# A change to a kernel

A Trainium2 kernel in raw Bass. Each change is traced through the code before it is run; then its result is given, and at the end why.

## The inputs

From the reference program:

~~~python
D_MODEL = 1024
BATCH = 1
SEQ = 256
DEPTH = 2
DEC_BATCH = 8
DEC_SEQ = 4
PAST_LEN = 1024
PAGE_SIZE = 128
HEAD_DIM = 64
N_HEADS = D_MODEL // HEAD_DIM
H_SB = N_HEADS // 2
H_MOBA = N_HEADS - H_SB
MOBA_BLOCK = 256
MOBA_TOPK = 3
NSA_HQ = N_HEADS
NSA_HKV = 4
NSA_GROUP = NSA_HQ // NSA_HKV
CMP_BLOCK = 32
CMP_STRIDE = 16
CMP_HIDDEN = 256
SLC_BLOCK = 64
SLC_TOPK = 16
WINDOW = 512
D_FF = ((8 * D_MODEL + 3 * 256 - 1) // (3 * 256)) * 256
ROPE_THETA = 10000.0
NORM_EPS = 1e-6
SB_QBLOCK = 128
GATHER_QBLOCK = 16
N_EVEN = (DEPTH + 1) // 2
N_ODD = DEPTH // 2
EVEN_IN = 3 * N_HEADS * HEAD_DIM
ODD_IN = NSA_HQ * HEAD_DIM + 6 * NSA_HKV * HEAD_DIM + 3 * NSA_HQ
NEG_BIG = -1e30
FORCE_SCORE = 1e9
kernel_name = 'hybrid_stickbreak_moba_nsa_step'
_drawn_inputs = setup_inputs
def setup_inputs(seed: int = 0) -> dict:
    key = jax.random.key(seed)
    ks = jax.random.split(key, 24)
    n_pages = PAST_LEN // PAGE_SIZE
    n_pool = (5 * DEC_BATCH * n_pages + 3) // 4
    win_eff = min(WINDOW, PAST_LEN)
    f32 = jnp.float32
    def nrm(k, shape, scale=1.0):
        return jax.random.normal(k, shape, f32) * scale
    def gain(k, shape):
        return 1.0 + 0.02 * jax.random.normal(k, shape, f32)
    page_table = jax.random.permutation(ks[0], n_pool)[:DEC_BATCH * n_pages].reshape(DEC_BATCH, n_pages).astype(jnp.int32)
    return {
        'x_prompt': nrm(ks[1], (BATCH, SEQ, D_MODEL)),
        'x_sample': nrm(ks[2], (DEC_BATCH, DEC_SEQ, D_MODEL)),
        'cache_kv0': nrm(ks[3], (N_EVEN, n_pool, PAGE_SIZE, 2, N_HEADS, HEAD_DIM)),
        'cache_kv1': nrm(ks[4], (N_ODD, n_pool, PAGE_SIZE, 4, NSA_HKV, HEAD_DIM)),
        'state_win': nrm(ks[5], (N_ODD, DEC_BATCH, win_eff, 2, NSA_HKV, HEAD_DIM)),
        'page_table': page_table,
        'g_mix0': gain(ks[6], (N_EVEN, D_MODEL)),
        'w_in0': nrm(ks[7], (N_EVEN, D_MODEL, EVEN_IN), D_MODEL ** -0.5),
        'g_q0': gain(ks[8], (N_EVEN, HEAD_DIM)),
        'g_k0': gain(ks[9], (N_EVEN, HEAD_DIM)),
        'w_out0': nrm(ks[10], (N_EVEN, N_HEADS * HEAD_DIM, D_MODEL), (N_HEADS * HEAD_DIM) ** -0.5),
        'g_mix1': gain(ks[11], (N_ODD, D_MODEL)),
        'w_in1': nrm(ks[12], (N_ODD, D_MODEL, ODD_IN), D_MODEL ** -0.5),
        'g_q1': gain(ks[13], (N_ODD, HEAD_DIM)),
        'g_k1': gain(ks[14], (N_ODD, 3, HEAD_DIM)),
        'cmp_pe': nrm(ks[15], (N_ODD, 2, CMP_BLOCK, HEAD_DIM), 0.1),
        'cmp_w1': nrm(ks[16], (N_ODD, 2, CMP_BLOCK * HEAD_DIM, CMP_HIDDEN), (CMP_BLOCK * HEAD_DIM) ** -0.5),
        'cmp_w2': nrm(ks[17], (N_ODD, 2, CMP_HIDDEN, HEAD_DIM), CMP_HIDDEN ** -0.5),
        'w_out1': nrm(ks[18], (N_ODD, NSA_HQ * HEAD_DIM, D_MODEL), (NSA_HQ * HEAD_DIM) ** -0.5),
        'g_ffn': gain(ks[19], (DEPTH, D_MODEL)),
        'w_gu': nrm(ks[20], (DEPTH, D_MODEL, 2 * D_FF), D_MODEL ** -0.5),
        'w_down': nrm(ks[21], (DEPTH, D_FF, D_MODEL), D_FF ** -0.5),
    }
def setup_inputs(seed=0):
    import zlib
    import numpy as np
    out = dict(_drawn_inputs(seed))
    spreads = {}
    factors = {'g_mix0': 2.722,
     'g_q0': 8.0,
     'g_k0': 5.224,
     'g_mix1': 2.819,
     'g_q1': 8.0,
     'g_k1': 4.141,
     'g_ffn': 2.985,
     'cmp_pe': 4.449}
    for name, (base, spread) in spreads.items():
        noise = np.random.default_rng([zlib.crc32(name.encode()), seed]).standard_normal(out[name].shape)
        drawn = base * np.exp(spread * noise) if base else spread * noise
        out[name] = __import__('jax').numpy.asarray(drawn.astype(out[name].dtype))
    for name, factor in factors.items():
        out[name] = (out[name] * factor).astype(out[name].dtype)
    return out
~~~

## The kernel

This version passes the check below. Parts that the changes do not touch are left out, as marked.

~~~python
from contextlib import ExitStack
import concourse.bass as bass
from concourse import mybir
import numpy as np
F32 = mybir.dt.float32
I32 = mybir.dt.int32
ALU = mybir.AluOpType
ACT = mybir.ActivationFunctionType
AX = mybir.AxisListType.X
P = 128
D = 1024
KD = D // P
TP, NB, NQ = 256, 8, 4
TS = NB * NQ
T = TP + TS
PAST, PAGE = 1024, 128
NPG = PAST // PAGE
HD, NH, NKV = 64, 16, 4
DFF = 2816
FT = DFF // P
# ... lines 21 to 23 left out
KVW = NKV * HD
WIN = 512
NWB = WIN // P
NCS = PAST // 16 - 1
NCP = TP // 16 - 1
CH = 256
# ... lines 30 to 50 left out
    half = HD // 2
# ... lines 52 to 75 left out
    at, off = 0, {}
    for name, a in c.items():
        off[name] = (at, a.shape[1])
        at += a.shape[1]
    return np.ascontiguousarray(np.concatenate(list(c.values()), 1).astype(np.float32)), off
def trunk(nc, off, x_prompt, x_sample, cache_kv0, cache_kv1, state_win, page_table, w_in0, w_out0, w_in1, w_out1,
# ... lines 82 to 84 left out
    with ctx:
        def sb(name, cols, dt=F32, rows=P):
            return ctx.enter_context(nc.sbuf_tensor(name, [rows, cols], dt))
        def sem(name):
            return ctx.enter_context(nc.semaphore(name))
        hT = sb("hT", KD * T)[:].rearrange("p (k t) -> p k t", t=T)
        xT = sb("xT", KD * T)[:].rearrange("p (k t) -> p k t", t=T)
        oT = xT
# ... lines 93 to 99 stand in the diff
        big = sb("big", 2 * 8 * 512)
        KT = big[:].rearrange("p (b i n) -> p b i n", b=2, i=8)
# ... lines 102 to 104 left out
        R = sb("rows", 4 * RW)[:].rearrange("p (r n) -> p r n", r=4)
        pq = sb("pq", 2944)
        qb0 = pq[:, 0:2048].rearrange("p (b i c) -> p b i c", b=NB, i=8)
# ... lines 108 to 115 stand in the diff
        vcp = sb("vcp", KVW)
        w2 = sb("w2", 4 * HD)[:].rearrange("p (k h n) -> p k h n", k=2, h=2)
        ct = sb("ct", sum(n for _, n in off.values()))
        gc = sb("gc", 4 * KD)
        gr = sb("gr", 6 * HD)
        pec = sb("pec", 32)
# ... lines 122 to 128 stand in the diff
        gp = sb("gp", NH * 6)[:].rearrange("p (h n) -> p h n", h=NH)
        gs = sb("gs", 12)[:].rearrange("p (g n) -> p g n", g=4)
        st = sb("st", 96)
        osm = sb("osm", 2 * HD)[:].rearrange("p (b n) -> p b n", b=2)
        ps = [ctx.enter_context(nc.psum_tensor(f"ps{i}", [P, 512], F32)) for i in range(8)]
        def C(name, a=0, b=None, rows=P):
            o, n = off[name]
            return ct[0:rows, o + a:o + (n if b is None else b)]
        zero = C("causal", P, P + 1)
        ident = C("ident")
        def rep(ap, axis, n):
            a = ap.unsqueeze(axis)
# ... lines 141 to 147 stand in the diff
        n_ps = [sem(f"meansq{i}") for i in range(4)]
        n_rc = [sem(f"recip{i}") for i in range(4)]
        n_rs = [sem(f"rstd{i}") for i in range(4)]
        n_x = [sem(f"normed{i}") for i in range(4)]
        L2 = range(2)
        in_p, in_e, in_q = ([sem(f"{n}{i}") for i in L2] for n in ("in_done", "in_kept", "in_sample_kept"))
        q_rc, q_rs, q_d = [sem(f"qk_recip{i}") for i in L2], [sem(f"qk_rstd{i}") for i in L2], [sem(f"roped{i}") for i in L2]
        t_p, t_e = [sem(f"qk_turned{i}") for i in L2], [sem(f"qk_kept{i}") for i in L2]
        a_s, a_g, a_m = [sem(f"pscores{i}") for i in L2], sem("psigmoids"), [sem(f"pmax{i}") for i in L2]
        a_e, a_w, a_t = [sem(f"pexp{i}") for i in L2], [sem(f"pweights{i}") for i in L2], [sem(f"pturned{i}") for i in L2]
        a_te, a_pv, a_oe = [sem(f"pkept{i}") for i in L2], [sem(f"pvdone{i}") for i in L2], [sem(f"pokept{i}") for i in L2]
        qb_z, qb_d = [sem(f"qb_zero{i}") for i in L2], [sem(f"qb_ready{i}") for i in L2]
        k_p, k_a, k_d = ([sem(f"{n}{i}") for i in range(3)] for n in ("k_turned", "k_kept_act", "k_kept_dve"))
        k_s, k_n = [sem(f"dscores{i}") for i in L2], [sem(f"dnew{i}") for i in L2]
        r_sg, r_ps = sem("dsigmoids"), [sem(f"scores_read{i}") for i in L2]
        r_m, r_e = [sem(f"dmax{i}") for i in L2], [sem(f"dexp{i}") for i in L2]
        r_w, r_t, r_te = [sem(f"dweights{i}") for i in L2], [sem(f"dturned{i}") for i in L2], [sem(f"dkept{i}") for i in L2]
        v_c, v_x = [sem(f"pv_chunk{i}") for i in L2], [sem(f"heads_picked{i}") for i in L2]
        v_t, v_e = [sem(f"o_turned{i}") for i in L2], [sem(f"o_kept{i}") for i in L2]
        i_m, i_e, i_w, i_p = sem("cmp_max"), sem("cmp_exp"), sem("cmp_probs"), sem("importance")
        i_r = sem("importance_read")
        c_b, c_be, c_h, c_he, c_w, c_we = (sem(n) for n in ("cmp_bias", "cmp_bias_kept", "cmp_hidden", "cmp_silu", "cmp_out", "cmp_kept"))
        p_h, p_he, p_w, p_we = (sem(n) for n in ("pcmp_hidden", "pcmp_silu", "pcmp_out", "pcmp_kept"))
        g_s, g_d, g_l, g_p = sem("gates_done"), sem("gates_stored"), sem("gates_rows"), sem("gates_prompt")
        o_p, o_e = [sem(f"out_done{i}") for i in L2], [sem(f"out_added{i}") for i in L2]
# ... lines 173 to 179 stand in the diff
                 [(0, 0, 8, 2), (1, 512, 8, 2), (2, NQ1, 4, 3), (3, NQ1 + 2 * KVW, 4, 4), (4, NQ1 + 4 * KVW, 4, 5)])
        def full_chunks(l, pos):
# ... lines 182 to 184 left out
        w1_h = cmp_w1[0].rearrange("k (i p) n -> p k i n", p=P)
        plan = []
        def slot_view(s, a, b, **kw):
# ... lines 188 to 209 stand in the diff
            plan.append((("w1", k), p_h, 2 * (k + 1)))
        order = [("k1", 0), ("k1", 1)]
# ... lines 212 to 214 left out
            order += [("v1", 2 * g), ("v1", 2 * g + 1)]
        for kind, b in order:
# ... lines 217 to 223 stand in the diff
            s = i % SLOTS
            fill[s] += 16 * n_dmas(e[0])
            place[e[0]], landed[e[0]] = s, fill[s]
        def take(eng, *name):
            s = place[name]
            eng.wait_ge(s_slot[s], landed[name])
            return ring[:, s, :]
# ... lines 231 to 245 stand in the diff
                                             max_val=cache_kv0.shape[1] - 1), 1)
# ... lines 247 to 257 stand in the diff
                    sp.wait_ge(freed, value)
# ... lines 259 to 295 left out
                for dst, src in jobs:
                    if isinstance(src, tuple):
                        c, b, pg, part = src
                        src = c[page(b, pg), :, part, :].rearrange("g s n -> (g s) n")
                    sp.dma_start(dst, src).then_inc(s_slot[s], 16)
        @block.tensor
        def _(pe):
            mm = nc.tensor.matmul
# ... lines 304 to 310 stand in the diff
                        last = turn(ps[2 * t + j][:, i * P:i * P + WT[t]],
                                    proj[0:WT[t], t, (4 * j + i) * P:(4 * j + i + 1) * P], WT[t])
                    last.then_inc(x_t, 1)
            def mean_rows(i):
                pe.wait_ge(n_sq[i], KD)
# ... lines 316 to 351 left out
            def turn_qk(l, lo, hi):
# ... lines 353 to 357 left out
                for i in range(lo, hi):
# ... lines 359 to 362 left out
                    for j, a in enumerate(cols):
                        last = turn(ps[i % 6][:, j * P:j * P + WT[t]], proj[0:WT[t], t, a:a + P], WT[t])
                    last.then_inc(t_p[l], 1)
# ... lines 366 to 373 stand in the diff
                    mm(ps[h % 2][:, P:3 * P], q[:, P:2 * P], k[:, 0:2 * P], start=True, stop=True).then_inc(a_s[0], 1)
                def turn_w(h):
                    pe.wait_ge(a_w[0], h + 1)
# ... lines 377 to 381 left out
                def values(h):
# ... lines 383 to 387 left out
                    mm(o, proj[:, 0, v:v + HD], pair_first(PTp[:, h % 2, 0:384]), start=True, stop=False)
                    mm(o[:, P:2 * P], proj[:, 1, v:v + HD], PTp[:, h % 2, 256:384], start=False, stop=True).then_inc(a_pv[0], 1)
# ... lines 390 to 399 stand in the diff
                return x[:, 0:256]
            def decode_k0():
                pe.wait_ge(qb_d[0], 1)
                for cc in range(17):
                    if cc < 16:
                        src = take(pe, "k0", cc // 2, cc % 2)
# ... lines 406 to 431 left out
            def turn_o(l, i):
                pe.wait_ge(v_x[l], i + 1)
                if i >= 1:
                    pe.wait_ge(v_e[l], i)
# ... lines 436 to 474 stand in the diff
                    for j in range(4):
# ... lines 476 to 481 left out
            def ffn(l):
# ... lines 483 to 498 left out
                for n in range(8):
                    cg, kh = n // 2, n % 2
                    src = take(pe, "down", l, n)[:, 0:11 * 256].rearrange("p (k n) -> p k n", k=11)
                    if cg >= 2 and kh == 0:
                        pe.wait_ge(d_e[l], 2 * (cg - 1))
                    for j in range(2):
                        for k in range(11):
# ... lines 506 to 564 stand in the diff
                    for hf in range(2):
# ... lines 566 to 570 left out
                hv = hidp.rearrange("p j (h n) -> p j h n", h=NKV)
# ... lines 572 to 580 left out
            def prompt1():
                def scores(h):
                    if h >= 2:
                        pe.wait_ge(a_m[1], h - 1)
                    hb, kv = 64 * (h % 2), h // 4
                    q = qT[hb:hb + 64, h // 2, :]
                    A, B = ps[2 * (h % 2)], ps[2 * (h % 2) + 1]
                    for br, bank in ((0, A), (1, B)):
                        k = kT[hb:hb + 64, 4 * br + kv, :]
                        mm(bank[:, 0:P], q[:, 0:P], k[:, 0:P], start=True, stop=True)
                        mm(bank[:, P:3 * P], q[:, P:2 * P], k[:, 0:2 * P], start=True, stop=True)
                    for t in range(2):
                        last = mm(A[:, 384 + t * NCP:384 + (t + 1) * NCP], q[:, t * P:(t + 1) * P], kcp[hb:hb + 64, kv, :],
                                  start=True, stop=True)
                    last.then_inc(a_s[1], 1)
# ... lines 596 to 606 left out
                def values(h):
# ... lines 608 to 614 left out
                    for br in range(2):
                        v = NQ1 + (3 + 2 * br) * KVW + kv * HD
                        mm(o, proj[:, 0, v:v + HD], X[:, br * 384:br * 384 + 256], start=False, stop=False)
                        last = mm(o[:, P:2 * P], proj[:, 1, v:v + HD], X[:, br * 384 + 256:br * 384 + 384], start=False, stop=br == 1)
                    last.then_inc(a_pv[1], 1)
# ... lines 620 to 629 stand in the diff
                if g >= 1:
                    pe.wait_ge(r_ps[1], g)
                for b2 in range(2):
                    b = 2 * g + b2
                    lo = 64 * b2
# ... lines 635 to 665 left out
            def decode_v1(g):
# ... lines 667 to 684 left out
                for b2 in range(2):
# ... lines 686 to 696 left out
                    mm(o, PT1[0:NCS, 14, lo:lo + 64], vc[0:NCS, b, :], start=False, stop=True).then_inc(v_c[1], 1)
# ... lines 698 to 700 left out
            pe.wait_ge(q_d[0], 6)
# ... lines 702 to 715 stand in the diff
            turn_qk(1, 0, 6)
# ... lines 717 to 742 left out
        def _(act):
            f = nc.scalar.activation
            def copy(out, in_):
                return f(out, in_, ACT.Copy)
# ... lines 747 to 855 left out
            def rows0(g):
                act.wait_ge(k_s[0], 64 * (g + 1))
                act.wait_ge(k_n[0], 4 * (g + 1))
                if g:
                    act.wait_ge(r_t[0], 6 * g)
                for row, s in ((0, SC), (1, -SC)):
                    for j in range(2):
                        f(R[:, row, j * 512:(j + 1) * 512], ps[j][:, :], ACT.Sigmoid, scale=s)
                    last = f(R[:, row, PAST:PAST + TS], ps[4][:, 0:32], ACT.Sigmoid, scale=s)
                last.then_inc(r_sg, 1)
                act.wait_ge(r_m[0], g + 1)
                f(R[:, 3, 0:PAST + TS], R[:, 3, 0:PAST + TS], ACT.Exp, scale=SC, bias=st[:, 40:41],
                  accum_out=st[:, 41:42]).then_inc(r_e[0], 1)
            def keep_o(l, i):
                act.wait_ge(v_t[l], i + 1)
                for b2 in range(2):
                    v = ps[4][0:64, P + 64 * b2:P + 64 * b2 + 64].rearrange("p (i e q) -> p i e q", e=2, q=NQ)
                    c = TP + (2 * i + b2) * NQ
                    for e in range(2):
                        last = copy(oT[e * 64:e * 64 + 64, :, c:c + NQ], v[:, :, e, :])
                last.then_inc(v_e[l], 1)
            def keep_p0(g):
# ... lines 878 to 884 stand in the diff
                        last = copy(PT0[0:TS, y, 8, :], v[0:TS, 0, :])
                    last.then_inc(r_te[0], 1)
            def ffn(l):
                act.wait_ge(n_rc[2 * l + 1], 1)
                f(rst, R[:, 3, T:2 * T], ACT.Sqrt).then_inc(n_rs[2 * l + 1], 1)
                for j in range(FT):
                    a = (j % 2) * T
                    act.wait_ge(u_g[l], j + 1)
# ... lines 893 to 920 stand in the diff
                    W, b = R[:, h % 3, :], 24 * (h % 3)
# ... lines 922 to 962 left out
            def keep_p1(g):
                for i in range(4):
# ... lines 965 to 968 left out
                    else:
# ... lines 970 to 976 stand in the diff
            prompt0()
# ... lines 978 to 993 stand in the diff
                last = f(gates[0:WT[t], t, :], proj[0:WT[t], t, N1 - 48:N1], ACT.Sigmoid)
            last.then_inc(g_s, 1)
            for j in range(4):
                act.wait_ge(p_h, j + 1)
                f(hidp[:, j, :], ps[j][:, 0:NKV * NCP], ACT.Silu, bias=cb[:, j:j + 1]).then_inc(p_he, 1)
# ... lines 999 to 1027 left out
        def _(dve):
            v = nc.vector
            chained = [0]
            def link(ins):
                chained[0] += 1
                ins.then_inc(ch, 1)
                dve.wait_ge(ch, chained[0])
# ... lines 1035 to 1163 left out
            def pick(l, i):
                H = (8, NKV)[l]
                dve.wait_ge(v_c[l], (4 * (i + 1), 2 * (i + 1))[l])
                if i >= 2:
                    dve.wait_ge(v_t[l], i - 1)
                A = R[:, 2, 512:512 + H * HD]
                link(tt(A.rearrange("p (h d) -> p h d", h=H), ps[5][:, 0:H * HD].rearrange("p (h d) -> p h d", h=H),
                        rep(C(f"head{l}"), 2, HD), ALU.mult))
                v.reduce_sum(osm[:, i % 2, :], A.rearrange("p (h d) -> p d h", h=H), AX).then_inc(v_x[l], 1)
# ... lines 1173 to 1176 left out
            def ffn(l):
                norm_cols(2 * l + 1)
                for j in range(FT):
                    a = (j % 2) * T
                    dve.wait_ge(u_p[l], j + 1)
                    if j >= 2:
                        dve.wait_ge(u_a[l], j - 1)
# ... lines 1184 to 1228 stand in the diff
                v.tensor_copy(vcp[0:NCP, :], ps[4][0:NCP, 0:KVW]).then_inc(p_we, 1)
                dve.wait_ge(g_s, 1)
# ... lines 1231 to 1256 left out
                def second(h):
                    W, b, parts = views(h)
                    dve.wait_ge(a_e[1], h + 1)
                    link(v.reciprocal(st[:, b + 18:b + 24], st[:, b + 12:b + 18]))
                    link(tt(st[:, b + 18:b + 24], st[:, b + 18:b + 24], gp[:, h, :], ALU.mult))
                    for x, lo, hi, step in parts:
                        last = tt(x, x, rep(st[:, b + 18 + lo:b + 18 + hi:step], 2, x.shape[2]), ALU.mult)
                    last.then_inc(a_w[1], 1)
# ... lines 1265 to 1291 left out
            def rows1(g):
# ... lines 1293 to 1313 left out
                ts(st[:, 56:58], st[:, 48:50], -SC, None, ALU.mult).then_inc(r_m[1], 1)
                dve.wait_ge(r_e[1], g + 1)
                link(v.reciprocal(st[:, 48:50], st[:, 58:60]))
# ... lines 1317 to 1338 stand in the diff
            dve.wait_ge(g_l, 64)
# ... lines 1340 to 1351 left out
        def _(pool):
# ... lines 1353 to 1387 left out
            for p in range(8):
                for e in range(2):
                    h = 2 * (p % 4) + e
# ... lines 1391 to 1396 stand in the diff
            nc.gpsimd.memset(pq[:, 0:1024], 0.0).then_inc(qb_z[1], 1)
# ... lines 1398 to 1438 left out
def kernel(**inputs):
# ... lines 1440 to 1442 left out
    table, off = constants()
# ... lines 1444 to 1451 left out
    args = [nc.dram_tensor("in_" + n, a.shape, mybir.dt.from_np(a.dtype), kind="ExternalInput").ap() for n, a in arrays.items()]
    args += [nc.dram_tensor(f"out_{i}", s, F32, kind="ExternalOutput").ap() for i, s in enumerate(_OUTS)]
    args.append(nc.dram_tensor("gate_scratch", (NB, NH, NQ, 3), F32, kind="Internal").ap())
# ... lines 1455 to 1457 left out
~~~

## The check

Each version is built for the chip and then run in the instruction-level simulator with its race detector on. The run must end, and the outputs must be finite and agree with the reference within bounds. A version can fail by a data race, a semaphore race, a deadlock, NaN or inf, wrong values, a read of memory that it has not written, or a refusal by the build. The simulator fills memory that was never written with NaN and refuses most reads of bytes that still belong to an earlier tile.

## Change 1, to the kernel above

~~~diff
--- before.py
+++ after.py
@@ -93,7 +93,10 @@
         ring = sb("ring", SLOTS * SLOTW)[:].rearrange("p (s n) -> p s n", s=SLOTS)
         proj_t = sb("proj", 3 * N0)
         proj = proj_t[:].rearrange("p (t n) -> p t n", t=3)
-        w1r = proj_t[:, 0:2 * 16 * CH].rearrange("p (k i n) -> p k i n", k=2, i=16)
+        def w1r(k, i):
+            m = 16 * k + i
+            t, c = (m // 8, m % 8) if m < 24 else ((m - 24) // 4, 8 + m % 4)
+            return proj[:, t, c * CH:(c + 1) * CH]
         qT = sb("qT", KD * T)[:].rearrange("p (k t) -> p k t", t=T)
         kT = sb("kT", KD * T)[:].rearrange("p (k t) -> p k t", t=T)
         x2T, sqT = qT, kT
@@ -108,8 +111,9 @@
         PT0 = pq[:, 0:2304].rearrange("p (y c n) -> p y c n", y=2, c=9)
         qb1 = pq[:, 0:1024].rearrange("p (b i c) -> p b i c", b=NB, i=2)
         PT1 = pq[:, 1024:2944].rearrange("p (j n) -> p j n", j=15)
-        hid = pq[:, 1024:1024 + 4 * 252].rearrange("p (j n) -> p j n", j=4)
-        hidp = pq[:, 1024:1024 + 4 * 60].rearrange("p (j n) -> p j n", j=4)
+        pew = pq[:, 2304:2304 + 2 * CH]
+        hid = pq[:, 2304:2304 + 2 * 252].rearrange("p (j n) -> p j n", j=2)
+        hidp = pq[:, 2304:2304 + 4 * 60].rearrange("p (j n) -> p j n", j=4)
         kc = sb("kc", NB * 2 * NCS)[:].rearrange("p (b i n) -> p b i n", b=NB, i=2)
         vc = sb("vc", NB * KVW)[:].rearrange("p (b n) -> p b n", b=NB)
         kcp = sb("kcp", NKV * NCP)[:].rearrange("p (h n) -> p h n", h=NKV)
@@ -122,7 +126,8 @@
         cb = sb("cb", 4)
         rt = sb("rt", 3)
         rst = R[:, 3, 0:T]
-        smp = sb("smp", 2 * P)[:].rearrange("p (b n) -> p b n", b=2)
+        smp_t = sb("smp", 2 * P)
+        smp = smp_t[:].rearrange("p (b n) -> p b n", b=2)
         pages = sb("pages", NB * NPG, I32, 1)
         ss = sb("ss", 3 * 28)[:].rearrange("p (t n) -> p t n", t=3)
         gates = sb("gates", 3 * 48)[:].rearrange("p (t n) -> p t n", t=3)
@@ -141,7 +146,7 @@
             shape = list(a.shape)
             shape[axis] = n
             return a.broadcast_to(shape)
-        s_page, s_x, s_const, s_kv, s_out, s_w1 = (sem(n) for n in ("s_page", "s_x", "s_const", "s_kv", "s_out", "s_w1"))
+        s_page, s_x, s_first, s_const, s_kv, s_out, s_w1 = (sem(n) for n in ("s_page", "s_x", "s_first", "s_const", "s_kv", "s_out", "s_w1"))
         s_slot = [sem(f"s_slot{i}") for i in range(SLOTS)]
         x_t, x_e, y_t, y_e = sem("x_turned"), sem("x_kept"), sem("y_turned"), sem("y_kept")
         n_sq = [sem(f"squares{i}") for i in range(4)]
@@ -173,7 +178,7 @@
         u_p, u_g, u_u, u_a, u_e = ([sem(f"{n}{i}") for i in L2] for n in ("gu_done", "g_scaled", "u_scaled", "silu_done", "act_kept"))
         c_a = sem("pe_times_w1")
         d_p, d_e = [sem(f"down_done{i}") for i in L2], [sem(f"down_added{i}") for i in L2]
-        ch = sem("vector_chain")
+        ch, pch = sem("vector_chain"), sem("pool_chain")
         nin = [[min(512, n - c) for c in range(0, n, 512)] for n in (N0, N1)]
         IN_ORDER = ([1, 3, 0, 2, 4, 5], [0, 1, 2, 3, 5, 4])
         ROPED = ([(1, 512, 8, 0), (3, 1536, 8, 1)],
@@ -188,22 +193,40 @@
             return ring[:, s, a:b]
         for i, n in enumerate(IN_ORDER[0]):
             plan.append((("in", 0, n), in_p[0], 3 * (i + 1)))
+        plan.insert(1, (("late",), None, 0))
         for cc in range(16):
             plan.append((("k0", cc // 2, cc % 2), k_p[0], 8 * (cc + 1)))
-        for cc in range(16):
-            plan.append((("v0", cc // 2, cc % 2), v_c[0], cc + 1))
+            if cc in (2, 3):
+                plan.append((("w1r", cc - 2), None, 0))
+        steps, nc_steps = [], 0
+        for b in range(NB):
+            if b % 4 == 0:
+                steps.append(("turn", b // 4))
+            for half in range(2):
+                steps.append(("v", b, half))
+                if b >= 1:
+                    for _ in range(4):
+                        steps.append(("c", nc_steps))
+                        nc_steps += 1
+            if b % 2 == 1:
+                steps.append(("pick", b // 2))
+                if b >= 3:
+                    steps.append(("back", b // 2 - 1))
+        steps += [("c", n) for n in range(nc_steps, 8 * (NB + 1))]
+        steps.append(("back", 3))
+        for step in steps:
+            if step[0] == "v":
+                plan.append((("v0", step[1], step[2]), v_c[0], 2 * step[1] + step[2] + 1))
+            elif step[0] == "c" and step[1] % 8 == 0 and step[1] // 8 < NB:
+                plan.append((("cmp", step[1] // 8), k_p[1], step[1] + 8))
         def ffn_plan(l):
             for n in range(2):
                 plan.append((("out", l, n), o_p[l], 4 * (n + 1)))
             for n in range(FT // 2):
                 plan.append((("gu", l, n), u_p[l], 2 * (n + 1)))
-                if l == 0 and n == 4:
-                    plan.append((("w1r",), None, 0))
             for n in range(8):
                 plan.append((("down", l, n), d_p[l], n + 1))
         ffn_plan(0)
-        for b in range(NB):
-            plan.append((("cmp", b), k_p[1], 8 * (b + 1)))
         for i, n in enumerate(IN_ORDER[1]):
             plan.append((("in", 1, n), in_p[1], 3 * (i + 1)))
         for k in range(2):
@@ -217,7 +240,7 @@
             plan.append(((kind, b),) + ((k_p[2], 6 * (b + 1)) if kind == "k1" else (v_c[1], b + 1)))
         ffn_plan(1)
         place, landed, fill = {}, {}, [0] * SLOTS
-        ringed = [e for e in plan if e[0] != ("w1r",)]
+        ringed = [e for e in plan if e[2]]
         def n_dmas(name):
             return {"k0": 4, "v0": 4, "gu": 2, "cmp": NPG, "k1": NPG + 1, "v1": NPG + 1}.get(name[0], 1)
         for i, e in enumerate(ringed):
@@ -231,15 +254,18 @@
         block = ctx.enter_context(nc.Block())
         @block.sync
         def _(sp):
-            sp.dma_start(pages[:], page_table.rearrange("b n -> (b n)").unsqueeze(0)).then_inc(s_page, 16)
-            sp.dma_start(ct[:], consts).then_inc(s_const, 16)
+            n_first = off["group"][0]
+            sp.dma_start(ct[:, 0:n_first], consts[:, 0:n_first]).then_inc(s_first, 16)
             for t in range(2):
                 sp.dma_start(proj[:, t, 0:D], x_prompt[0, t * P:(t + 1) * P, :]).then_inc(s_x, 16)
             sp.dma_start(proj[0:TS, 2, 0:D], x_sample.rearrange("b q d -> (b q) d")).then_inc(s_x, 16)
-            sp.dma_start(gc[:], gcol).then_inc(s_const, 16)
-            sp.dma_start(gr[:], grow).then_inc(s_const, 16)
-            sp.dma_start(pec[:], pecol).then_inc(s_const, 16)
-            sp.dma_start(w2[:, :, :, :], cmp_w2[0].rearrange("k (h p) n -> p k h n", p=P)).then_inc(s_const, 16)
+            sp.dma_start(gc[:], gcol).then_inc(s_first, 16)
+            sp.dma_start(pages[:], page_table.rearrange("b n -> (b n)").unsqueeze(0)).then_inc(s_page, 16)
+            def late_constants():
+                sp.dma_start(ct[:, n_first:], consts[:, n_first:]).then_inc(s_const, 16)
+                sp.dma_start(gr[:], grow).then_inc(s_const, 16)
+                sp.dma_start(pec[:], pecol).then_inc(s_const, 16)
+                sp.dma_start(w2[:, :, :, :], cmp_w2[0].rearrange("k (h p) n -> p k h n", p=P)).then_inc(s_const, 16)
             sp.wait_ge(s_page, 16)
             def page(b, pg):
                 return bass.ds(sp.value_load(pages[0:1, b * NPG + pg:b * NPG + pg + 1], min_val=0,
@@ -247,11 +273,21 @@
             i = 0
             for name, _, _ in plan:
                 kind = name[0]
+                if kind == "late":
+                    late_constants()
+                    continue
                 if kind == "w1r":
-                    sp.wait_ge(o_p[0], 1)
-                    sp.wait_ge(s_kv, 48)
-                    sp.dma_start(w1r[:, 0], w1_h[:, 0]).then_inc(s_w1, 16)
-                    sp.dma_start(w1r[:, 1], w1_h[:, 1]).then_inc(s_w1, 16)
+                    if name[1] == 0:
+                        sp.wait_ge(t_p[0], 12)
+                        sp.wait_ge(s_kv, 48)
+                        for t in range(3):
+                            sp.dma_start(proj[:, t, 0:8 * CH].rearrange("p (i n) -> p i n", n=CH),
+                                         w1_h[:, t // 2, 8 * (t % 2):8 * (t % 2) + 8, :]).then_inc(s_w1, 16)
+                    else:
+                        sp.wait_ge(a_pv[0], NH)
+                        for t in range(2):
+                            sp.dma_start(proj[:, t, 8 * CH:12 * CH].rearrange("p (i n) -> p i n", n=CH),
+                                         w1_h[:, 1, 8 + 4 * t:12 + 4 * t, :]).then_inc(s_w1, 16)
                     continue
                 if i >= SLOTS:
                     _, freed, value = ringed[i - SLOTS]
@@ -304,7 +340,7 @@
             def turn(out, in_, rows=P):
                 return nc.tensor.transpose(out, in_, C("ident", 0, rows, rows))
             pe.wait_ge(s_x, 48)
-            pe.wait_ge(s_const, 80)
+            pe.wait_ge(s_first, 32)
             for t in range(3):
                 for j in range(2):
                     for i in range(4):
@@ -366,8 +402,10 @@
                 pe.wait_ge(t_e[l], hi)
             def prompt0():
                 def scores(h):
-                    if h >= 2:
-                        pe.wait_ge(a_w[0], h - 1)
+                    if h >= 10:
+                        pe.wait_ge(a_m[0], h - 9)
+                    elif h >= 2:
+                        pe.wait_ge(a_g, h - 1)
                     hb = 64 * (h % 2)
                     q, k = qT[hb:hb + 64, h // 2, :], kT[hb:hb + 64, h // 2, :]
                     mm(ps[h % 2][:, 0:P], q[:, 0:P], k[:, 0:P], start=True, stop=True)
@@ -390,10 +428,10 @@
                 scores(0)
                 scores(1)
                 for h in range(NH + 1):
+                    if h + 2 < NH:
+                        scores(h + 2)
                     if h < NH:
                         turn_w(h)
-                    if h + 2 < NH:
-                        scores(h + 2)
                     if h >= 1:
                         values(h - 1)
             def pair_first(x):
@@ -436,39 +474,35 @@
                 if l == 1:
                     pe.wait_ge(i_r, min(i + 3, 4))
                 turn(ps[4][0:64, P:2 * P], osm[:, i % 2, :]).then_inc(v_t[l], 1)
-            def decode_v0(g):
+            def turn_weights0(g):
                 pe.wait_ge(r_w[0], 2 * (g + 1))
                 for i in range(6):
                     y, c0 = i // 3, 4 * (i % 3)
                     n = g * 6 + i
-                    if n >= 2:
-                        pe.wait_ge(r_te[0], n - 1)
+                    if n >= 1:
+                        pe.wait_ge(r_te[0], n)
                     for c in range(c0, min(c0 + 4, 9)):
                         w = P if c < 8 else TS
-                        last = turn(ps[6 + i % 2][0:w, (c - c0) * P:(c - c0 + 1) * P], R[:, 3 * y, c * P:c * P + w])
+                        last = turn(ps[7][0:w, (c - c0) * P:(c - c0 + 1) * P], R[:, 3 * y, c * P:c * P + w])
                     last.then_inc(r_t[0], 1)
                 pe.wait_ge(r_te[0], 6 * (g + 1))
-                for bl in range(4):
-                    b = 4 * g + bl
-                    n = b // 2
-                    if bl % 2 == 0 and n >= 1:
-                        pe.wait_ge(v_x[0], n)
-                    for half in range(2):
-                        src = take(pe, "v0", b, half)
-                        for r in range(4):
-                            c = half * 4 + r
-                            for y in range(2):
-                                lo = (bl % 2) * 64 + y * 32
-                                last = mm(ps[5][lo:lo + 32, :], PT0[:, y, c, 32 * bl:32 * bl + 32],
-                                          src[:, r * D + y * 512:r * D + (y + 1) * 512], start=c == 0, stop=False)
-                        if half == 1:
-                            for y in range(2):
-                                lo = (bl % 2) * 64 + y * 32
-                                last = mm(ps[5][lo:lo + 32, :], PT0[0:TS, y, 8, 32 * bl:32 * bl + 32],
-                                          proj[0:TS, 2, 2 * D + y * 512:2 * D + (y + 1) * 512], start=False, stop=True)
-                        last.then_inc(v_c[0], 1)
-                    if bl % 2 == 1 and n >= 1:
-                        turn_o(0, n - 1)
+            def values0(b, half):
+                bl = b % 4
+                if b % 2 == 0 and half == 0 and b >= 2:
+                    pe.wait_ge(v_x[0], b // 2)
+                src = take(pe, "v0", b, half)
+                for r in range(4):
+                    c = half * 4 + r
+                    for y in range(2):
+                        lo = (bl % 2) * 64 + y * 32
+                        last = mm(ps[5][lo:lo + 32, :], PT0[:, y, c, 32 * bl:32 * bl + 32],
+                                  src[:, r * D + y * 512:r * D + (y + 1) * 512], start=c == 0, stop=False)
+                if half == 1:
+                    for y in range(2):
+                        lo = (bl % 2) * 64 + y * 32
+                        last = mm(ps[5][lo:lo + 32, :], PT0[0:TS, y, 8, 32 * bl:32 * bl + 32],
+                                  proj[0:TS, 2, 2 * D + y * 512:2 * D + (y + 1) * 512], start=False, stop=True)
+                last.then_inc(v_c[0], 1)
             def project_out(l):
                 for n in range(2):
                     src = take(pe, "out", l, n).rearrange("p (k n) -> p k n", k=8)
@@ -506,59 +540,66 @@
                             last = mm(ps[(cg % 2) * 2 + j][:, 0:T], src[:, k, j * P:(j + 1) * P], actT[:, kh * 11 + k, :],
                                       start=kh == 0 and k == 0, stop=kh == 1 and k == 10)
                     last.then_inc(d_p[l], 1)
-            def compress_cache():
-                pe.wait_ge(s_w1, 32)
-                pe.wait_ge(d_e[0], KD)
-                pe.wait_ge(c_a, 1)
-                for j in range(4):
-                    last = mm(ps[4][:, j:j + 1], R[:, 0, j * P:(j + 1) * P], C("mean", 0, 1), start=True, stop=True)
-                last.then_inc(c_b, 1)
-                def second(b):
-                    pe.wait_ge(c_he, 4 * (b + 1))
-                    if b >= 1:
-                        pe.wait_ge(c_we, b)
-                    else:
-                        pe.wait_ge(c_be, 1)
-                    hv = hid.rearrange("p j (h n) -> p j h n", h=NKV)
-                    for par in range(2):
-                        for kp in range(2):
-                            for hf in range(2):
-                                mm(ps[5][par * 64:par * 64 + 64, kp * NCS:(kp + 1) * NCS], w2[:, 0, hf, :], hv[:, hf, 2 * kp + par, :],
-                                   start=hf == 0, stop=hf == 1)
-                    for h in range(NKV):
+            def second_k(b):
+                pe.wait_ge(c_he, 4 * b + 2)
+                if b >= 1:
+                    pe.wait_ge(c_we, 2 * b)
+                for par in range(2):
+                    for kp in range(2):
                         for hf in range(2):
-                            last = mm(ps[4][0:NCS, h * HD:(h + 1) * HD], hv[:, 2 + hf, h, :], w2[:, 1, hf, :],
-                                      start=hf == 0, stop=hf == 1)
-                    last.then_inc(c_w, 1)
-                for bb in range(NB + 1):
-                    if bb < NB:
-                        src = take(pe, "cmp", bb)
-                    if bb >= 1:
+                            h = 2 * kp + par
+                            last = mm(ps[6][par * 64:par * 64 + 64, kp * NCS:(kp + 1) * NCS], w2[:, 0, hf, :],
+                                      hid[:, hf, h * NCS:(h + 1) * NCS], start=hf == 0, stop=hf == 1)
+                last.then_inc(c_w, 1)
+            def second_v(b):
+                pe.wait_ge(c_he, 4 * b + 4)
+                pe.wait_ge(c_we, 2 * b + 1)
+                for h in range(NKV):
+                    for hf in range(2):
+                        last = mm(ps[6][0:NCS, P + h * HD:P + (h + 1) * HD], hid[:, hf, h * NCS:(h + 1) * NCS], w2[:, 1, hf, :],
+                                  start=hf == 0, stop=hf == 1)
+                last.then_inc(c_w, 1)
+            cmp_src = [None]
+            def compress(n):
+                bb, i = n // 8, n % 8
+                if n == 0:
+                    pe.wait_ge(r_ps[0], 2)
+                    pe.wait_ge(r_sg, 2)
+                    pe.wait_ge(c_a, 1)
+                    for j in range(4):
+                        last = mm(ps[0][:, j:j + 1], pew[:, j * P:(j + 1) * P], C("mean", 0, 1), start=True, stop=True)
+                    last.then_inc(c_b, 1)
+                    pe.wait_ge(c_be, 1)
+                if bb < NB:
+                    if i == 0:
+                        cmp_src[0] = take(pe, "cmp", bb)
+                    if n >= 2:
+                        pe.wait_ge((k_a, k_d)[n % 2][1], n // 2)
+                    for r in range(4):
+                        a = (4 * (i % 2) + r) * 512 + (i // 2) * P
+                        last = turn(ps[2 + n % 2][:, r * P:(r + 1) * P], cmp_src[0][:, a:a + P])
+                    last.then_inc(k_p[1], 1)
+                if bb >= 1:
+                    b, j = bb - 1, i // 2
+                    if i == 0:
                         pe.wait_ge(k_a[1], 4 * bb)
                         pe.wait_ge(k_d[1], 4 * bb)
-                    for i in range(8):
-                        if bb < NB:
-                            n = bb * 8 + i
-                            if n >= 2:
-                                pe.wait_ge((k_a, k_d)[n % 2][1], n // 2)
-                            for r in range(4):
-                                a = (4 * (i % 2) + r) * 512 + (i // 2) * P
-                                last = turn(ps[6 + n % 2][:, r * P:(r + 1) * P], src[:, a:a + P])
-                            last.then_inc(k_p[1], 1)
-                        if bb >= 1:
-                            b, j = bb - 1, i // 2
-                            if b >= 1 and i == 1:
-                                second(b - 1)
-                            if i % 2 == 0 and b >= 1:
-                                pe.wait_ge(c_he, 4 * (b - 1) + j + 1)
-                            for o in range(8 * (i % 2), 8 * (i % 2) + 8):
-                                last = mm(ps[j][:, 0:NKV * NCS], w1r[:, j // 2, o, (j % 2) * P:(j % 2 + 1) * P],
-                                          KT[:, b % 2, (j // 2) * 4:(j // 2) * 4 + 4, o:o + 8 * (NCS - 1) + 1:8],
-                                          start=o == 0, stop=o == 15)
-                            if i % 2 == 1:
-                                last.then_inc(c_h, 1)
-                second(NB - 1)
-                pe.wait_ge(c_we, NB)
+                        if b == 0:
+                            pe.wait_ge(s_w1, 80)
+                    if i % 2 == 0 and 4 * b + j >= 2:
+                        pe.wait_ge(c_he, 4 * b + j - 1)
+                    for o in range(8 * (i % 2), 8 * (i % 2) + 8):
+                        last = mm(ps[j % 2][:, 0:NKV * NCS], w1r(j // 2, o)[:, (j % 2) * P:(j % 2 + 1) * P],
+                                  KT[:, b % 2, (j // 2) * 4:(j // 2) * 4 + 4, o:o + 8 * (NCS - 1) + 1:8],
+                                  start=o == 0, stop=o == 15)
+                    if i % 2 == 1:
+                        last.then_inc(c_h, 1)
+                    if i == 4:
+                        second_k(b)
+                    if i == 0 and b >= 1:
+                        second_v(b - 1)
+                    if n == 8 * (NB + 1) - 1:
+                        second_v(b)
             def compress_prompt():
                 for k in range(2):
                     src = take(pe, "w1", k).rearrange("p (i n) -> p i n", i=16)
@@ -620,10 +661,10 @@
                 scores(0)
                 scores(1)
                 for h in range(NH + 1):
+                    if h + 2 < NH:
+                        scores(h + 2)
                     if h < NH:
                         turn_w(h)
-                    if h + 2 < NH:
-                        scores(h + 2)
                     if h >= 1:
                         values(h - 1)
             def decode_k1(g):
@@ -702,14 +743,20 @@
             turn_qk(0, 0, 12)
             prompt0()
             decode_k0()
-            for g in range(2):
-                decode_v0(g)
-            turn_o(0, 3)
+            for step in steps:
+                if step[0] == "turn":
+                    turn_weights0(step[1])
+                elif step[0] == "v":
+                    values0(*step[1:])
+                elif step[0] == "back":
+                    turn_o(0, step[1])
+                elif step[0] == "c":
+                    compress(step[1])
             pe.wait_ge(a_oe[0], 8)
             pe.wait_ge(v_e[0], 4)
+            pe.wait_ge(c_we, 2 * NB)
             project_out(0)
             ffn(0)
-            compress_cache()
             project_in(1)
             pe.wait_ge(in_e[1], 3 * len(nin[1]))
             pe.wait_ge(q_d[1], 6)
@@ -878,7 +925,7 @@
                 for i in range(6):
                     y, c0 = i // 3, 4 * (i % 3)
                     act.wait_ge(r_t[0], g * 6 + i + 1)
-                    v = ps[6 + i % 2][:, :].rearrange("p (c n) -> p c n", c=4)
+                    v = ps[7][:, :].rearrange("p (c n) -> p c n", c=4)
                     if i % 3 < 2:
                         last = copy(PT0[:, y, c0:c0 + 4, :], v)
                     else:
@@ -893,28 +940,23 @@
                     if j >= 2:
                         act.wait_ge(u_e[l], j - 1)
                     f(R[:, 1, a:a + T], R[:, 0, a:a + T], ACT.Silu).then_inc(u_a[l], 1)
-            def compress_cache():
-                act.wait_ge(c_be, 1)
-                for bb in range(NB + 1):
-                    for i in range(8):
-                        if bb < NB and i % 2 == 0:
-                            act.wait_ge(k_p[1], bb * 8 + i + 1)
-                            if bb >= 2:
-                                act.wait_ge(c_h, 4 * (bb - 1))
-                            keep_pairs(f, copy, bb, i, ps[6]).then_inc(k_a[1], 1)
-                        if bb >= 1 and i % 2 == 1:
-                            b, j = bb - 1, i // 2
-                            act.wait_ge(c_h, 4 * b + j + 1)
-                            if b >= 1:
-                                act.wait_ge(c_w, b)
-                            f(hid[:, j, :], ps[j][:, 0:NKV * NCS], ACT.Silu, bias=cb[:, j:j + 1]).then_inc(c_he, 1)
-            def keep_pairs(f_, cp, bb, i, bank):
-                blk = i // 2
-                for e in range(2):
-                    for par in range(2):
-                        last = cp(KT[par * 64:par * 64 + 64, bb % 2, 2 * blk + e, (i % 2) * 256:(i % 2) * 256 + 256],
-                                  bank[e * 64:e * 64 + 64, par::2])
-                return last
+            def compress(n):
+                bb, i = n // 8, n % 8
+                if bb < NB and i % 2 == 0:
+                    act.wait_ge(k_p[1], n + 1)
+                    if bb >= 2:
+                        act.wait_ge(c_h, 4 * (bb - 1))
+                    for e in range(2):
+                        for par in range(2):
+                            last = copy(KT[par * 64:par * 64 + 64, bb % 2, i + e, 0:256], ps[2][e * 64:e * 64 + 64, par::2])
+                    last.then_inc(k_a[1], 1)
+                if bb >= 1 and i % 2 == 1:
+                    b, j = bb - 1, i // 2
+                    act.wait_ge(c_be, 1)
+                    act.wait_ge(c_h, 4 * b + j + 1)
+                    if j >= 2 or b >= 1:
+                        act.wait_ge(c_w, 2 * b + j // 2)
+                    f(hid[:, j % 2, :], ps[j % 2][:, 0:NKV * NCS], ACT.Silu, bias=cb[:, j:j + 1]).then_inc(c_he, 1)
             def prompt1():
                 def probs(h):
                     act.wait_ge(a_m[1], h + 1)
@@ -970,7 +1012,6 @@
                         copy(PT1[0:TS, 12:14, :], v[0:TS, 0:2, :])
                         last = copy(PT1[0:NCS, 14, :], v[0:NCS, 2, :])
                     last.then_inc(r_te[1], 1)
-            act.wait_ge(s_const, 80)
             squares(0, x_e)
             project_in(0)
             keep_qk(0, 0, 12)
@@ -978,16 +1019,18 @@
             keep_k0(0)
             rows0(0)
             keep_k0(1)
-            keep_p0(0)
-            rows0(1)
-            keep_o(0, 0)
-            keep_p0(1)
-            for i in range(1, 4):
-                keep_o(0, i)
+            for step in steps:
+                if step[0] == "turn":
+                    keep_p0(step[1])
+                    if step[1] == 0:
+                        rows0(1)
+                elif step[0] == "back":
+                    keep_o(0, step[1])
+                elif step[0] == "c":
+                    compress(step[1])
             squares(1, o_e[0])
             ffn(0)
             squares(2, d_e[0])
-            compress_cache()
             project_in(1)
             keep_qk(1, 0, 8)
             for t in range(3):
@@ -1184,45 +1227,32 @@
                         dve.wait_ge(u_e[l], j - 1)
                     tt(R[:, 0, a:a + T], ps[2 * (j % 3)][:, 0:T], rst, ALU.mult).then_inc(u_g[l], 1)
                     tt(R[:, 2, a:a + T], ps[2 * (j % 3) + 1][:, 0:T], rst, ALU.mult).then_inc(u_u[l], 1)
-                if l == 0:
-                    dve.wait_ge(u_a[l], FT)
-                    dve.wait_ge(s_w1, 32)
-                    for i in range(16):
-                        for k in range(2):
-                            acc, w, s_ = R[:, 0, k * CH:(k + 1) * CH], w1r[:, k, i, :], pec[:, k * 16 + i:k * 16 + i + 1]
-                            if i == 0:
-                                last = ts(acc, w, s_, None, ALU.mult)
-                            else:
-                                last = v.scalar_tensor_tensor(acc, w, s_, acc, ALU.mult, ALU.add)
-                        if i < 15:
-                            link(last)
-                    last.then_inc(c_a, 1)
                 for i in range(KD):
                     cg, j = i // 2, i % 2
                     dve.wait_ge(d_p[l], 2 * (cg + 1))
                     tt(hT[:, i, :], hT[:, i, :], ps[(cg % 2) * 2 + j][:, 0:T], ALU.add).then_inc(d_e[l], 1)
-            def compress_cache():
-                dve.wait_ge(c_b, 1)
-                ts(cb[:, :], ps[4][:, 0:4], float(D), None, ALU.mult).then_inc(c_be, 1)
-                def keep_second(b):
-                    dve.wait_ge(c_w, b + 1)
-                    v.tensor_copy(kc[:, b, :, :], ps[5][:, 0:2 * NCS].rearrange("p (i n) -> p i n", i=2))
-                    v.tensor_copy(vc[0:NCS, b, :], ps[4][0:NCS, 0:KVW]).then_inc(c_we, 1)
-                for bb in range(NB + 1):
-                    for i in range(1, 8, 2):
-                        if bb < NB:
-                            dve.wait_ge(k_p[1], bb * 8 + i + 1)
-                            if bb >= 2:
-                                dve.wait_ge(c_h, 4 * (bb - 1))
-                            blk = i // 2
-                            for e in range(2):
-                                for par in range(2):
-                                    last = v.tensor_copy(KT[par * 64:par * 64 + 64, bb % 2, 2 * blk + e, 256:512],
-                                                         ps[7][e * 64:e * 64 + 64, par::2])
-                            last.then_inc(k_d[1], 1)
-                        if bb >= 2 and i == 1:
-                            keep_second(bb - 2)
-                keep_second(NB - 1)
+            def compress(n):
+                bb, i = n // 8, n % 8
+                if n == 0:
+                    dve.wait_ge(c_b, 1)
+                    ts(cb[:, :], ps[0][:, 0:4], float(D), None, ALU.mult).then_inc(c_be, 1)
+                if bb < NB and i % 2 == 1:
+                    dve.wait_ge(k_p[1], n + 1)
+                    if bb >= 2:
+                        dve.wait_ge(c_h, 4 * (bb - 1))
+                    for e in range(2):
+                        for par in range(2):
+                            last = v.tensor_copy(KT[par * 64:par * 64 + 64, bb % 2, i - 1 + e, 256:512],
+                                                 ps[3][e * 64:e * 64 + 64, par::2])
+                    last.then_inc(k_d[1], 1)
+                if i == 5 and bb >= 1:
+                    dve.wait_ge(c_w, 2 * (bb - 1) + 1)
+                    v.tensor_copy(kc[:, bb - 1, :, :], ps[6][:, 0:2 * NCS].rearrange("p (i n) -> p i n", i=2)).then_inc(c_we, 1)
+                last_step = n == 8 * (NB + 1) - 1
+                if (i == 1 and bb >= 2) or last_step:
+                    b = bb - 1 if last_step else bb - 2
+                    dve.wait_ge(c_w, 2 * b + 2)
+                    v.tensor_copy(vc[0:NCS, b, :], ps[6][0:NCS, P:P + KVW]).then_inc(c_we, 1)
             def prompt1():
                 dve.wait_ge(p_w, 1)
                 v.tensor_copy(kcp[:, :, :], ps[5][:, 0:NKV * NCP].rearrange("p (h n) -> p h n", h=NKV))
@@ -1317,22 +1347,25 @@
                 link(tt(st[:, 48:50], st[:, 48:50], gs[:, g, 1:3], ALU.mult))
                 ts(S[:, 0:PAST + TS], S[:, 0:PAST + TS], st[:, 48:49], None, ALU.mult)
                 ts(W[:, 0:WIN + TS], W[:, 0:WIN + TS], st[:, 49:50], None, ALU.mult).then_inc(r_w[1], 1)
-            dve.wait_ge(s_const, 80)
+            dve.wait_ge(s_first, 32)
             dve.wait_ge(x_e, 6)
             for k in range(KD):
                 ts(xT[:, k, :], hT[:, k, :], gc[:, k:k + 1], None, ALU.mult).then_inc(n_x[0], 1)
             norm_rows(0)
+            dve.wait_ge(s_const, 64)
             norm_rope(0)
             prompt0()
             keep_k0(0)
             rows0(0)
             keep_k0(1)
             rows0(1)
-            for i in range(4):
-                pick(0, i)
+            for step in steps:
+                if step[0] == "pick":
+                    pick(0, step[1])
+                elif step[0] == "c":
+                    compress(step[1])
             project_out(0)
             ffn(0)
-            compress_cache()
             norm_rows(2)
             norm_rope(1)
             prompt1()
@@ -1391,6 +1424,21 @@
                     last = nc.gpsimd.tensor_copy(qb0[e * 64:e * 64 + 64, :, p, h * NQ:(h + 1) * NQ],
                                                  qT[e * 64:e * 64 + 64, p, TP:T].rearrange("p (b q) -> p b q", q=NQ))
             last.then_inc(qb_d[0], 1)
+            pool.wait_ge(s_const, 64)
+            pool.wait_ge(s_w1, 80)
+            n_ch = 0
+            for i in range(16):
+                for k in range(2):
+                    acc, e = pew[:, k * CH:(k + 1) * CH], pec[:, k * 16 + i:k * 16 + i + 1]
+                    if i == 0:
+                        nc.gpsimd.tensor_scalar(acc, w1r(k, i), e, None, ALU.mult).then_inc(pch, 1)
+                        n_ch += 1
+                        continue
+                    pool.wait_ge(pch, n_ch)
+                    nc.gpsimd.tensor_scalar(smp_t[:, 0:CH], w1r(k, i), e, None, ALU.mult).then_inc(pch, 1)
+                    pool.wait_ge(pch, n_ch + 1)
+                    nc.gpsimd.tensor_tensor(acc, acc, smp_t[:, 0:CH], ALU.add).then_inc(c_a if (i, k) == (15, 1) else pch, 1)
+                    n_ch += 2
             scale_by_gain(1, x2T, o_e[0])
             gate_up(0)
             scale_by_gain(2, xT, d_e[0])
~~~

### Trace

1. The hunks, in order.
 - w1r becomes a function over `proj` columns 0..3071 of tiles 0 and 1, and 0..2047 of tile 2.
 - `pew`, `hid` and `hidp` move to `pq` 2304 and up.
 - `smp_t` is named; `s_first` and `pch` are added.
 - The plan gains "late" and two "w1r" entries, and `steps` interleaves decode_v0 with compression.
 - The sync queue splits the constants and loads w1 in 3+2 DMAs.
 - PE waits on `s_first`; prompt0 `scores` waits on `a_g`/`a_m` and is issued earlier, in prompt1 as well.
 - decode_v0 is split, with transposed weights in bank 7 only.
 - compress uses banks 0,1 (hidden), 2,3 (turns), 6 (second).
 - ACT, DVE and Pool follow; the weighted sum moves from DVE to Pool.

2. Map of w1r. m=0..7 is tile 0, c 0..7; 8..15 tile 1; 16..23 tile 2; 24..27 is tile 0, c 8..11; 28..31 tile 1, c 8..11. DMA t=0: k=0, i 0..7 to tile 0; t=1: k=0, i 8..15; t=2: k=1, i 0..7. Second part: t=0 brings k=1, i 8..11 to columns 2048..3071; t=1 brings i 12..15. These match. Five DMAs give `s_w1` 80, the value waited on.

3. Is `proj` free when overwritten? N0 is EVEN_IN = 3072: q 0..1023, k 1024..2047, v 2048..3071. The first part overwrites q and k of all tiles after `t_p[0] >= 12` (all turned) and `s_kv >= 48`, the cache stores. Sample v sits in tile 2, columns 2048..3071, which w1r never takes, and values0 reads `proj[0:TS, 2, 2*D...]` there. Prompt v goes after `a_pv[0] >= NH`. `t_p` increments follow the turns that read, and PE completes in order. This closes.

4. Sync queue order: can the w1r waits block a ring load that PE needs first? The first w1r stands after k0 cc=2, the second after cc=3. `t_p[0] >= 12` needs in-tiles, which precede. `a_pv[0] >= 16` needs prompt0, which takes no ring tile. It does need `s_const >= 64` for norm_rope, and late sits at plan index 1, before every blocking wait but the first ring load. `s_kv` 48 is incremented in omitted lines, and the passing code waited for the same total. No cycle.

5. Constants split. `ct[:, 0:n_first]` ends at "group". PE's first use is `ident`; ACT drops its own `s_const` wait. Does ACT read any constant? `squares(0, x_e)` follows `x_e`, which follows PE's `s_first`; `zero` comes from "causal". Whether ident, mean and causal precede "group" in the table is in the omitted constants. DVE waits `s_first` 32 and later 64 of `s_const`: four DMAs, 64. ACT's bias reads in prompt work follow DVE work after that wait. Pool waits `s_const` 64 before `pec`. PE's `C("mean")` for mean_rows comes before late constants if mean lies after group; this is left out. The name of the split suggests it is first, but no line shows it.

6. prompt0 scores. New wait: h in 2..9 waits `a_g >= h-1`, h >= 10 waits `a_m[0] >= h-9`. Heads 0..7 are stick-breaking with sigmoid on ACT; heads 8..15 are MoBA with max on DVE. For h=2 `a_g >= 1`: head 0 sigmoid read bank 0. For h=9 `a_g >= 8`: head 7. For h=10 `a_m[0] >= 1`: head 8. The indexing fits one increment per head. The old wait `a_w[0] >= h-1` stood for all reads of the bank, including any by exp or DVE. Does a MoBA head's exp read PSUM after the max? The lines are omitted; the MoBA max semaphore's shape in layer 1 (`a_m[1], h-1`) already frees banks that way, with probs in R. In layer 1 rows in `R[:, h % 3, :]` triple-buffer, so W of h+3 does share with h, and that guard is in omitted lines.

7. Issuing scores(h+2) before turn_w(h): does a cycle form? At loop h, scores(h+2) needs `a_g >= h+1`, head h's sigmoid, which needs scores(h), already issued. No cycle. In layer 1, scores(h+2) needs `a_m[1] >= h+1`, the same shape; the DVE wait for a free row cannot exceed turn_w(h-1), issued before.

8. Bank use during the interleave. Bank 4 holds turn_o at columns P..2P and the new scores in columns 0..63 (ACT reads `ps[4][:, 0:32]`); rows0(1) reads it. Turn 1 stands at b=4; compress begins at b=1, so n=0 waits `r_ps[0] >= 2` and `r_sg >= 2`, the reads of score banks 0..3 by both groups. ACT order: steps start with turn 0, keep_p0(0), rows0(1), then compress, so `r_sg` 2 comes after keep_p0(0). rows0(1) waits `r_t[0] >= 6`, done by turn_weights0(0), which PE issued earlier. It then waits `r_m[0] >= 2`, from DVE rows0(1), which precedes DVE's steps. No cycle. back 0 (turn_o) comes at b=3; bank 4 was read by rows0(1) already.

9. DVE in rows0(1): does it write R rows 0..3 while turn_weights0(0) reads rows 0 and 3? `r_t` 6 guards ACT as before. turn_weights0(1) at b=4 waits `r_w[0] >= 4`. PT0 overwritten by keep_p0(1) for b>=4: the keep_p0 wait stands in the diff, with a PE order where turns follow the values of b<=3; the turn is issued after those matmuls and ACT waits `r_t`. Closed. pick writes `R[:, 2, 512:1536]` or so while rows0(1) is finished on DVE; turn_weights0(1) reads rows 0 and 3 only, so row 2 is clear.

10. pq overlap: PT0 spans 0..2303, `pew` 2304..2815, `hid` 2304..2807, PT1 reaches 2943. hid shares bytes with pew. First hid write: ACT waits `c_be >= 1`, after c_b, after the PE matmuls reading pew. Closed. pew's first write by Pool: `pq` beyond 2304 had no earlier user but Pool's own first memset, which Pool has waited for (`qb_z[0]`), as qb0 ends at 2048. Pool's scratch `smp_t` columns 0..255: smp was used by layer-0 in_q work, whose copies precede t_p through the roped or turned chain; `s_w1 >= 80` implies `s_kv` 48 and `a_pv` 16. smp's reader is probably the project_in row turning (`in_q`), complete before turn_qk. Next writer in layer 1 follows project_out. Closed.

11. hidp now lies at 2304..2543, and PT1 reaches from 1024; hidp is consumed before PT1 turns. qb1 memset 0..1023 by Pool after `qb_z`: its guard is omitted.

12. compress loop. n=0: bb=0 turn into bank 2. n=2 waits `k_a[1] >= 1`; n=3 waits `k_d[1] >= 1`. Bank 2's earlier user, decode_k0's scores, passes `r_ps`. n=8: `k_a`, `k_d >= 4`, `s_w1`. j=0 into bank 0; j=2 at i=4 waits `c_he >= 1`. second_k(0) after i=4 waits `c_he >= 2`, from ACT at i=3: needs `c_h >= 2`, done at i=3. ACT at i=5 writes hid[0] after `c_w >= 1`. second_v(0) at n=16 after i=0 waits `c_he >= 4`, `c_we >= 1` (DVE i=5). ACT n=17 (b=1, j=0) waits `c_w >= 2`. PE n=20 second_k(1) waits `c_we >= 2`, DVE n=17. Last n=71: second_v(7) waits `c_he >= 32`, `c_we >= 15`; DVE takes `c_w >= 16` and raises 16, the awaited 2*NB. n=64..71 has bb=8, guarded.

13. Bank 6 before: k0 turns ended, kept. Bank 6 accumulation: each group closes before the next starts. cb at n=0 and hidden in bank 0: n=8 comes after `c_be`. Reading KT by `c_h >= 4*(bb-1)`: the k0 KT buffers were read by scores ordered before PE's n=0.

14. Ring order: plan order from steps: v b=0 halves, then v(1,0), cmp 0 at c 0, v(1,1). Steps give 8 c's per b, so cmp bb is taken where planned. The total is 8*9=72, of which 56 precede the tail. Freed values: v0 is 2b+half+1 and cmp is 8(bb+1), matching.

15. ACT against DVE cross order: pick(0) at b=1 after c 0..7; DVE compress(7) waits turn n=7, then pick waits `v_c >= 4`. PE never waits ahead of these. At b=4, turn 1 precedes; keep_p0(1) on ACT follows c 23. back 0 at b=3 needs `v_x >= 1`. Closed.

16. Pool instructions: `tensor_scalar` then `tensor_tensor`, each waited through `pch`. The i=0, k=1 instruction has no wait but raises `pch` beside k=0. At i=1, k=0, `n_ch` = 2, so both have finished. The last tensor_tensor raises `c_a` only. Pool placement: after `qb_d`, and qb1 memset follows elsewhere. Does Pool sit ahead of something PE needs before c_a? scale_by_gain(1) comes later. Gates no earlier work. DVE formerly waited on `u_a` and used R; both removed uses vanish together.

17. R rows in ffn: the old DVE sum used `R[:, 0]`, no longer. squares(1) follows `o_e`. project_out waits `c_we >= 16`, so banks 0..3 are free. In project_in(1), overwriting w1r in `proj` follows PE's compress; Pool's reads end before `c_a`, which PE has met.

18. Forecast. No fault is found. The riskiest new access is hid over pew, closed by `act.wait_ge(c_be, 1)`; the prompt scores' earlier release through `a_g`/`a_m` and the "group" split rest on omitted lines. The expectation is a pass.

Verdict before the run: it passes the check (chance of passing: 72 in 100).

### Result

The version failed with a data race.

~~~text
PsumBankConflict: PSUM bank conflict (core 0): PE WRITE(ps0) and the earlier DVE READ(ps0) both use PSUM bank 0, partitions 0-31, and nothing orders them: the earlier instruction is DVE instruction #498 and engine PE is only synchronized with DVE instructions through #497.
Prior Instruction I-13204 : DVE TensorTensor wait:S[down_done0]>=6 out=[dt.float32@hT_set+1152:[[2304, 128], [1, 288]]] in=[dt.float32@hT_set+1152:[[2304, 128], [1, 288]], dt.float32@ps0_set:[[512, 128], [1, 288]]] op=AluOpType.add  update:S[down_added0]++1
Current Instruction I-8672 :  PE Matmult wait:S[normed2]>=1 out=[dt.float32@ps0_set:[[512, 128], [1, 512]]] in=[dt.float32@ring_set+4096:[[12288, 128], [1, 512]], dt.float32@xT_set:[[2304, 128], [1, 128]]] start_tensor_calc=True stop_tensor_calc=False tile_size=(128, 128) tile_position=(0, 0) 
~~~

## Trying a fix

PE's matmul in `project_in(1)` writes bank 0 while DVE #498 may still read it. That read waits `down_done0` >= 6, so it is `i = 4` (`cg` 2, `j` 0) of the adds in `ffn(0)`, on `ps[0]`. PE's last `d_e` wait in `ffn(0)` comes at `cg` 3 and asks for 4, which covers `i` 0 to 3; that fits #497. The matmul's own wait, `normed2` >= 1, likely implies only the first add. The deleted `compress_cache` held `pe.wait_ge(d_e[0], KD)` between `ffn(0)` and `project_in(1)`; moving compression forward lost it, and `c_we` before `project_out(0)` cannot stand for later reads. PE must wait for all eight adds before `project_in(1)`. Placed there, the wait also covers banks 1 to 3, and layer 1's `ffn` stays untouched.

~~~diff
--- before.py
+++ after.py
@@ -758,4 +758,5 @@
             project_out(0)
             ffn(0)
+            pe.wait_ge(d_e[0], KD)
             project_in(1)
             pe.wait_ge(in_e[1], 3 * len(nin[1]))
~~~

With `d_e[0]` at `KD`, every DVE read of banks 0 to 3 in `ffn(0)` precedes the first write of `project_in(1)`. The eight increments need only `d_p[0]`, which PE has already raised, so no cycle forms. The remaining risk is a second fault hidden behind this one, in layer 1: the earlier `scores(h + 2)` of `prompt1` or the moved `hidp`. Their printed guards hold, so a pass is expected. Chance of passing: 86 in 100.

The patched version passed the check.

The run confirms that the added wait removes the conflict; the patched version was not run on a chip. The patch cures the fault. It asks for more than bank 0 needs: `KD` is eight and five adds suffice there. That `normed2` follows the first add is a guess at left-out lines. The row guard of `prompt1` is left out, so the forecast for layer 1 rested on more than the printed guards.

## Why change 1 failed

The rule is on the Trainium skill's PSUM page: a TensorE write and a VectorE read in one bank and quadrant must be kept apart by a semaphore, since hardware does not arbitrate. Before the change, the wait inside `compress_cache` did this. On a chip an overlap would raise an error, and the colliding reads would mostly return wrong data.

The trace in hindsight. Step 17 fell short: "project_out waits `c_we >= 16`, so banks 0..3 are free" holds before `project_out`, but before `project_in(1)` the step checked only the SBUF bytes. It left unchecked whether PE's new neighbours, `ffn(0)` and `project_in(1)`, were ordered on the banks.

Step 16 wrote "both removed uses vanish together" for the DVE sum, but no step listed the waits of the removed PE block, so step 18's "No fault is found" missed the lost one. Step 9 also gives a wrong range for `pick` at layer 0: with 8 heads of 64 columns it ends at 1024, not 1536, which does no harm because only row 2 of `R` is written. Two more slips do no harm: step 4 overlooks the `s_page` wait, which stands before the plan loop and so before "late", and step 11 places the `qb1` memset after `qb_z`, where the printed line has the memset raise `qb_z[1]`.

The removed wait, the deleted call, the bank formula and DVE's `d_e` increments are printed in the diff; the wait `2 * (cg - 1)` is printed in the kernel. Counting them gives 4 adds observed against 5 needed for bank 0.

What guards the first matmul of `project_in(1)` stands in a left-out line and is seen only in the message, but the lost wait was enough to raise the question.

To carry over. When a block is moved away from between two phases on the TensorE queue, list the waits it held and recount, bank by bank, whether the phase that now follows is still ordered after the last VectorE or ScalarE access, read or write, to each PSUM bank and quadrant it writes.
